# A change to a kernel

A Trainium2 kernel in raw Bass. Each change is traced through the code before it is run; then its result is given, and at the end why.

## The inputs

From the reference program:

~~~python
D_MODEL = 1024
BATCH = 1
SEQ = 512
DEPTH = 1
MLA_HEADS = 8
MLA_NOPE = 64
MLA_ROPE = 32
MLA_QK = MLA_NOPE + MLA_ROPE
MLA_V = 64
Q_LORA = 256
KV_LORA = 128
ROPE_THETA = 10000.0
Q_BLOCK = 128
RWKV_HEADS = 8
RWKV_HEAD = 64
RWKV_WIDTH = RWKV_HEADS * RWKV_HEAD
DECAY_LORA = 64
AAA_LORA = 64
GATE_LORA = 128
RWKV_SLAB = 3 * RWKV_WIDTH + DECAY_LORA + AAA_LORA + GATE_LORA
GN_EPS = 64e-5
IN_SIZES = (Q_LORA, KV_LORA, MLA_ROPE, RWKV_SLAB, D_MODEL, D_MODEL)
D_IN = sum(IN_SIZES)
N_EXPERTS = 32
TOP_K = 4
D_FF = D_MODEL
SWIGLU_LIMIT = 7.0
SWIGLU_ALPHA = 1.702
EXPERT_BLOCK = 128
NORM_EPS = 1e-6
kernel_name = 'hybrid_mla_rwkv7_moe_adaln'
~~~

The reference program's inputs, by name, type and shape:

~~~text
x: float32 [1, 512, 1024]
c: float32 [1, 1024]
positions: int32 [1, 512]
ada_w: float32 [1, 1024, 6144]
ada_b: float32 [1, 6144]
norm_mix_w: float32 [1, 1024]
norm_ffn_w: float32 [1, 1024]
w_in: float32 [1, 1024, 4256]
q_a_norm_w: float32 [1, 256]
w_q_up: float32 [1, 256, 768]
kv_a_norm_w: float32 [1, 128]
w_kv_up: float32 [1, 128, 1024]
q_norm_w: float32 [1, 96]
k_norm_w: float32 [1, 96]
w_o_mla: float32 [1, 512, 1024]
rwkv_mu: float32 [1, 1792]
rwkv_w0: float32 [1, 512]
rwkv_w2: float32 [1, 64, 512]
rwkv_a0: float32 [1, 512]
rwkv_a2: float32 [1, 64, 512]
rwkv_g2: float32 [1, 128, 512]
rwkv_k_k: float32 [1, 512]
rwkv_k_a: float32 [1, 512]
rwkv_r_k: float32 [1, 8, 64]
rwkv_ln_w: float32 [1, 512]
rwkv_ln_b: float32 [1, 512]
rwkv_w_o: float32 [1, 512, 1024]
w_out: float32 [1, 1024, 1024]
w_router: float32 [1, 1024, 32]
b_router: float32 [1, 32]
w_gate_up: float32 [1, 32, 1024, 2048]
b_gate_up: float32 [1, 32, 2048]
w_down: float32 [1, 32, 1024, 1024]
b_down: float32 [1, 32, 1024]
~~~

## The kernel

This version passes the check below. Parts that the changes do not touch are left out, as marked.

~~~python
import math
from contextlib import ExitStack
import concourse.bass as bass
from concourse import mybir
F32 = mybir.dt.float32
F32R = mybir.dt.float32r
BF16 = mybir.dt.bfloat16
I32 = mybir.dt.int32
U32 = mybir.dt.uint32
ALU = mybir.AluOpType
ACT = mybir.ActivationFunctionType
AX_X = mybir.AxisListType.X
P = 128
SEQ, D = 512, 1024
SBUF_END = 229344
NT, KD = SEQ // P, D // P
# ... lines 17 to 28 left out
N_EXP, TOP_K, D_FF = 32, 4, 1024
# ... lines 30 to 38 left out
LEAST_JOBS, MOST_JOBS = N_EXP, N_EXP + (SEQ * TOP_K) // (96 + 1)
# ... lines 40 to 54 left out
    def at(self, name):
        return self.sem, self.value[name]
# ... lines 57 to 88 left out
    chunk, at = (OA, OB)[j // KD], slice(P * (j % KD), P * (j % KD) + P)
# ... lines 90 to 125 left out
        vec = g.steps(ctx, "a_vec", ["rows", "zero", "cols", "cond", "rstd", "mod", "w_hi", "mcol", "gain"]
                      + [x for k in ks for x in [f"hx{k}"] + ([f"w_lo{k // 2}"] if k % 2 else [])])
# ... lines 128 to 290 left out
        for at in (slice(0, 64), slice(64, P)):
# ... lines 292 to 327 left out
def phase_project(nc, g):
    with ExitStack() as ctx:
        tile = ([P, SEQ], F32)
        (g.w_hi, g.wa, g.sg, g.not_mu, g.ka, g.rn) = g.sb(ctx, w_hi=([P, 3, KD, P], F32R), wa=tile, sg=tile, not_mu=([P, NMU], F32), ka=tile, rn=([P, P], F32))
        quarter = lambda buf, i: buf[:, 2 * i:2 * i + 2, :].rearrange("p a (b n) -> p (a b) n", n=SEQ)
        sw, al, rk = quarter(g.x, 0), quarter(g.x, 1), quarter(g.mod, 0)
        csum, ew = quarter(g.mod, 1)[:, 0:2, :], quarter(g.mod, 1)[:, 2:4, :]
# ... lines 335 to 362 left out
        vec = g.steps(ctx, "b_vec", names("hl{}", KD) + ["not_mu", "w0", "w1", "w2", "l0", "l1"] + [x for i in f4 for x in (f"r{i}", f"w{i + 3}")] + ["late0"]
                      + [x for i in f4 for x in [f"k{i}", f"kk0{i}"] + ([f"w{i + 7}"])] + ["late1", "gain2"] + decay_names(0) + decay_names(1)
                      + ["nm", "rn", "w11", "v0"] + names("kk{}", 4) + forms(0) + ["wm"] + forms(1) + ["v1"] + decay_names(2) + forms(2) + ["v2", "v3"]
                      + decay_names(3) + forms(3) + names("bv{}", 4))
# ... lines 367 to 372 left out
        def _(sp):
# ... lines 374 to 392 left out
            for j, last in enumerate(("late0", "gain2")):
                sp.wait_ge(*vec.at(last))
# ... lines 395 to 708 left out
        vec = g.steps(ctx, "c_vec", vec_names)
# ... lines 710 to 1052 left out
def phase_mla(nc, g):
    with ExitStack() as ctx:
# ... lines 1055 to 1078 left out
        vec = g.steps(ctx, "d_vec", ["ones"] + names("yn{}", FT)
                      + [x for t in ts for x in [f"{n}{t}" for n in ("red", "c1_", "s2_", "c2_", "s1_", "o1_", "o2_", "rk", "k0_", "k1_", "kr_")]
                         + ([f"tq{t - 1}0", f"tq{t - 1}1", f"fr{t - 1}", f"fs{t - 1}"] if 0 < t < NT - 1 else []) + [f"rq{t}"]]
                      + ["mx0", "ng0", "mx1", "ng1", "tq30", "tq31", "fr2", "fs2", "fr3", "fs3"]
                      + [x for u in units for x in ([f"ov{u - 3}"] if u >= 3 else []) + ([f"mx{u}", f"ng{u}"] if u >= 2 else []) + ([f"rs{u - 1}"] if u else [])
                         + ([f"wl{AHEAD_AT.index(u - 1)}"] if u - 1 in AHEAD_AT else [])] + [f"rs{len(units) - 1}", f"ov{len(units) - 3}", f"ov{len(units) - 2}", f"ov{len(units) - 1}"])
# ... lines 1085 to 1096 left out
        last = len(units) - 1
# ... lines 1098 to 1106 left out
        def _(te):
# ... lines 1108 to 1179 left out
            for u in units:
                if 2 < u + 2 <= last:
# ... lines 1182 to 1185 left out
            values(last)
            te.wait_ge(*vec.at(f"ov{last}"))
# ... lines 1188 to 1197 left out
        def _(sc):
# ... lines 1199 to 1261 left out
            probs_copy(last)
# ... lines 1263 to 1266 left out
        def _(ve):
# ... lines 1268 to 1343 left out
            inverse(last)
            output(last - 2)
            output(last - 1)
            output(last)
def phase_output(nc, g):
    with ExitStack() as ctx:
# ... lines 1350 to 1368 left out
        vec = g.steps(ctx, "e_vec", names("ol{}", FT) + [f"wl{O_AHEAD}"] + names("yl{}", FT) + [x for j in js[O_AHEAD + 1:KD + O_AHEAD] for x in [f"wl{j}"] + ([f"p{j // 4 - 1}"] if j in (6, 10) else [])]
                      + [x for i in ks for x in [f"ob{i}"] + ([f"wl{KD + O_AHEAD + i}"] if O_AHEAD + i < KD else [])]
                      + [x for i in range(4) for x in (f"ga{2 * i}", f"ga{2 * i + 1}", f"p{i + 2}")] + both + names("s{}", 8)[1:] + ["p9", "p10"] + evens)
# ... lines 1372 to 1375 left out
        def _(sp):
# ... lines 1377 to 1379 left out
            for i, s, last in ((OA, pe, "oa7"), (OB, pe, "ob7"), (GA, vec, "p1"), (GA + 1, vec, "p3"), (GB, vec, "p5")):
                sp.wait_ge(*s.at(last))
# ... lines 1382 to 1593 left out
class Turns:
# ... lines 1595 to 1606 left out
    def again(self):
        self.done = 0
    def at(self, name, turn):
        return self.sem, self.n * turn + (self.n + self.place[name])
    def before(self, name, turn):
        return self.sem, self.n * turn + self.place[name]
G, CAP = 3, 96
SLOTS, UP, DOWN = 12, 8, 4
SPARE = SLOTS - UP
BLOCKS = SEQ // CAP + 1
# ... lines 1617 to 1622 left out
def load_bias(g, eng, e):
    eng.dma_start(g.bias_row[0:1, :], g.bias_rows[e, :]).then_inc(g.row_in, 16)
def gather_rows(g, po, at):
    po.indirect_dma_start(out=g.x_slot[0:CAP, :], out_offset=None, in_=g.h2_rows[:, :], in_offset=bass.IndirectOffsetOnAxis(ap=at, axis=0),
                          bounds_check=SEQ - 1, oob_is_err=False).then_inc(g.x_in, 16)
def add_rows(g, po, at, sem):
    po.indirect_dma_start(out=g.out[0], out_offset=bass.IndirectOffsetOnAxis(ap=at, axis=0), in_=g.y[0:CAP, :], in_offset=None,
                          bounds_check=SEQ - 1, oob_is_err=False, compute_op=ALU.add).then_inc(sem, 16)
def phase_route(nc, g):
    with ExitStack() as ctx:
# ... lines 1633 to 1665 left out
        vec = g.steps(ctx, "f_vec", ["ss"] + [f"h{k}" for k in ks[0::2]] + ["rstd", "merge", "c", "lgT", "lg0", "lg"]
                      + names("max{}", NT) + names("mi{}", NT) + ["idx", "neg", "choice", "mask", "mask2", "later4",
                         "home", "over", "b0", "b1", "b2", "b3", "b4", "part", "whole", "spread", "home_at", "base", "extra", "rank", "placed", "place", "place_i", "slot_i", "job_i", "slot_f", "job_f"]
# ... lines 1669 to 1693 left out
        def _(po):
            po.memset(g.in_slot[:, :, CAP:P].bitcast(F32), 0.0).then_inc(*pool("no_slot"))
# ... lines 1696 to 1700 left out
            gather_rows(g, po, g.row_of[0:CAP, 0:1])
# ... lines 1702 to 1798 left out
        def _(ve):
# ... lines 1800 to 1836 left out
            then(ve.tensor_scalar(block_sum[:, :], counts, float(CAP), 1.0, ALU.is_gt, ALU.add), "b0")
            for i in range(1, BLOCKS - 1):
                then(ve.scalar_tensor_tensor(block_sum[:, :], counts, float(CAP * (i + 1)), block_sum[:, :], ALU.is_gt, ALU.add), f"b{i}")
            ve.wait_ge(*pe.at("rank"))
            in_expert = ps[1][:, 0:N_EXP * NT].rearrange("p (t e) -> p t e", t=NT)
            then(ve.tensor_scalar(part, in_expert, 1.0 / CAP, 0.5 / CAP - 0.5, ALU.mult, ALU.add), "part")
            then(ve.tensor_scalar(whole, part, ROUND, ROUND, ALU.add, ALU.subtract), "whole")
            each = lambda row: row.unsqueeze(1).broadcast_to([P, NT, N_EXP])
            then(ve.scalar_tensor_tensor(part, whole, float(P - CAP), in_expert, ALU.mult, ALU.add), "spread")
# ... lines 1846 to 1859 left out
            for h in range(2):
                at, n = slice(8 * h, 8 * h + 8), 8
                ve.tensor_tensor(g.in_slot[:, at, 0:CAP], g.iota_row[:, 0:CAP].unsqueeze(1).broadcast_to([P, n, CAP]), slot_f[:, at].unsqueeze(2).broadcast_to([P, n, CAP]),
# ... lines 1863 to 1895 left out
def phase_experts(nc, g):
    with ExitStack() as ctx:
        (g.xT, g.bias_part, g.aT, g.row, g.tick, g.last_quarter, g.biased) = g.sb(ctx, xT=([P, KD, CAP], F32), bias_part=([P, 2, 512], F32), aT=([P, KD, CAP], F32), row=([P, 1], I32), tick=([P, 3], F32),
# ... lines 1899 to 1904 left out
        act = Turns(g.sem(ctx, "m_act"), ["aT", "quarter", "xh", "gc0", "gc1", "gc2", "y"])
        vec = Turns(g.sem(ctx, "m_vec"), ["aT", "ad0", "ad1", "ad2", "uc0", "ac0", "uc1", "ac1", "uc2", "ac2", "row", "xl", "share", "goal", "yw", "y"])
        pool = Turns(g.sem(ctx, "m_pool"), ["spread"])
# ... lines 1908 to 1911 left out
        ticked = g.sem(ctx, "ticked")
        x_in, y_out = g.x_in, g.sem(ctx, "y_out")
# ... lines 1914 to 1923 left out
        out_set = g.sem(ctx, "out_set")
# ... lines 1925 to 1930 left out
        def last_job(eng):
            return eng.value_load(g.table[0:1, 0:1], min_val=LEAST_JOBS - 1, max_val=MOST_JOBS - 1)
# ... lines 1933 to 1947 left out
        def _(sp):
# ... lines 1949 to 1955 left out
            last = last_job(sp)
# ... lines 1957 to 1960 left out
            for i, (t, n) in enumerate(bias_units[NT:]):
                sp.wait_ge(*first_vec.at(f"xb{NT + i}"))
                sp.dma_start(g.out[0, P * t:P * t + P, :], g.x[:, t, :]).then_inc(out_set, 16)
# ... lines 1964 to 1968 left out
            with sp.Fori(1, KEPT_TURN) as turn:
# ... lines 1970 to 1972 left out
            with sp.Fori(KEPT_TURN + 1, last) as turn:
                e, after = expert(sp, turn), expert(sp, turn + 1)
                loads(turn, bass.ds(e, 1), bass.ds(after, 1))
            e = expert(sp, last)
            sp.wait_ge(g.row_in, 16 * last + 32)
            for q in range(DOWN):
                sp.wait_ge(*was_used(UP + q, last))
# ... lines 1980 to 1982 left out
        def _(te):
            def features(i):
                for j in range(4):
                    k = 4 * i + j
                    mm = te.transpose(turn_bank[i][:, CAP * j:CAP * j + CAP], g.x_slot[0:CAP, P * k:P * k + P], g.ident[0:CAP, 0:CAP])
                return mm
            def up(s, k, raw=g.w_raw):
                first, last = k == 0, k == UP - 1
                for r in range(G):
                    for c in range(G):
                        at = slice(STRIP * c, STRIP * c + STRIP)
                        te.matmul(up_bank[r][at, :], g.xT[:, k, at], raw[:, s, 512 * r:512 * r + 512], start=first, stop=last)
                    mm = te.matmul(up_bank[r][CAP:P, :], g.xT[:, k, STRIP * r:STRIP * r + STRIP], raw[:, s, 512 * G:2048], start=first, stop=last)
                return mm
            def down(s, q):
                for r in range(2):
                    first, last, k = q == 0 and r == 0, q == DOWN - 1 and r == 1, 2 * q + r
                    for j in range(G):
                        for c in range(G):
                            at = slice(STRIP * c, STRIP * c + STRIP)
                            te.matmul(down_bank[j][at, 0:256], g.aT[:, k, at], g.w_raw[:, s, 1024 * r + 256 * j:1024 * r + 256 * j + 256], start=first, stop=last)
                        mm = te.matmul(down_bank[j][CAP:P, 0:256], g.aT[:, k, STRIP * j:STRIP * j + STRIP], g.w_raw[:, s, 1024 * r + 256 * G:1024 * r + 1024],
                                       start=first, stop=last)
                return mm
            def activations_turned(turn, marks):
                te.wait_ge(*vec.before("ac1", turn))
                te.wait_ge(*act.before("xh", turn))
                for b in range(G):
                    if b == 2:
                        te.wait_ge(*vec.before("ac2", turn))
                        te.wait_ge(*vec.before("xl", turn))
# ... lines 2014 to 2024 left out
            last = last_job(te)
# ... lines 2026 to 2048 left out
            def job(turn, loaded, from_kept=0):
                pe.again()
                te.wait_ge(*vec.before("ad2", turn))
                te.wait_ge(*act.before("xh", turn))
# ... lines 2053 to 2066 left out
                te.wait_ge(*act.before("y", turn))
                te.wait_ge(*vec.before("y", turn))
# ... lines 2069 to 2072 left out
            with te.Fori(0, KEPT_TURN) as turn:
                job(turn, loaded)
            job(KEPT_TURN, loaded, KEPT)
            with te.Fori(KEPT_TURN + 1, last) as turn:
                job(turn, loaded_later)
            activations_turned(last, last_pe)
            te.wait_ge(*last_act.at("aT"))
            te.wait_ge(*last_vec.at("aT"))
            te.wait_ge(*act.before("y", last))
            te.wait_ge(*vec.before("y", last))
            for q in range(DOWN):
                te.wait_ge(last_in[q], 16)
                mm = down(UP + q, q)
            mm.then_inc(*last_pe("d"))
        @block.scalar
        def _(sc):
            def features_copy():
                for k in range(4):
                    mm = sc.activation(g.xT[:, k, :], turn_bank[0][:, CAP * k:CAP * k + CAP], ACT.Identity, scale=g.mod_cols[:, 1, k:k + 1], bias=g.mod_cols[:, 0, k:k + 1])
                return mm
            def turned_copy():
                sc.activation(g.aT[:, 0:4, :], turn_bank[0][:, :].rearrange("p (k n) -> p k n", k=4)[:, :, 0:CAP], ACT.Copy, scale=1.0 / ALPHA)
                both = turn_bank[0][:, :].rearrange("p (b r n) -> p r b n", b=2, r=2)
                return sc.activation(g.aT[:, 6:8, 0:2 * STRIP].rearrange("p r (b n) -> p r b n", b=2), both[:, :, :, CAP:P], ACT.Copy, scale=1.0 / ALPHA)
            def quarter():
                return sc.copy(g.bias[CAP:P, :, :], g.last_quarter[CAP:P, :].unsqueeze(1).broadcast_to([STRIP, G, 512]))
            def gated(b):
                gate = g.biased[:, b, :].rearrange("p (n a) -> p n a", a=2)[:, :, 0]
                return sc.activation(gated_c[:, b, :], gate, ACT.Silu, scale=ALPHA)
            def rows():
                for j in range(G):
                    mm = sc.copy(g.y[STRIP * j:STRIP * j + STRIP, 256 * G:D], down_bank[j][CAP:P, 0:256])
                return mm
            last = last_job(sc)
            sc.wait_ge(*first_pe.at("xt0"))
            features_copy().then_inc(*first_act("xh"))
            sc.wait_ge(*first_pe.at("wT"))
            for t in ts:
                mm = sc.copy(g.wT[N_EXP * t:N_EXP * t + N_EXP, :], down_bank[2][0:N_EXP, P * t:P * t + P])
            mm.then_inc(*first_act("wT"))
            sc.wait_ge(*pool.credit())
            quarter().then_inc(*act.first("quarter"))
            load_bias(g, sc, slice(1, 2))
            sc.wait_ge(*first_pe.at("xt2"))
            features_copy().then_inc(*act.first("xh"))
            for b in range(G):
                sc.wait_ge(*vec.before(f"ad{b}", 0))
                gated(b).then_inc(*act.first(f"gc{b}" if b < G - 1 else "y"))
            with sc.Fori(0, last) as turn:
                sc.wait_ge(*pe.at("tr0", turn))
                turned_copy().then_inc(*act("aT"))
                sc.wait_ge(*pool.at("spread", turn))
                sc.wait_ge(*vec.before("ad2", turn))
                quarter().then_inc(*act("quarter"))
                load_bias(g, sc, bass.ds(expert(sc, turn + 2), 1))
                sc.wait_ge(*pe.at("xt0", turn))
                features_copy().then_inc(*act("xh"))
                sc.wait_ge(*vec.before("ac2", turn))
                for b in range(G):
                    sc.wait_ge(*vec.at(f"ad{b}", turn))
                    gated(b).then_inc(*act(f"gc{b}"))
                sc.wait_ge(*vec.at("share", turn))
                sc.wait_ge(*done(DOWN_DONE, turn))
                rows().then_inc(*act("y"))
            sc.wait_ge(*last_pe.at("tr0"))
            turned_copy().then_inc(*last_act("aT"))
            sc.wait_ge(*last_vec.at("share"))
            sc.wait_ge(*last_pe.at("d"))
            rows().then_inc(*last_act("y"))
        @block.gpsimd
        def _(po):
            def tick(i):
                po.tensor_tensor(g.tick[:, i:i + 1], g.ones[:, 0:1], g.ones[:, 0:1], ALU.mult).then_inc(ticked, 1)
            def spread():
                po.partition_broadcast(g.bias[:, :, :].rearrange("p b n -> p (b n)"), g.bias_row[0:1, 0:512 * G])
                return po.partition_broadcast(g.last_quarter[:, :], g.bias_row[0:1, 512 * G:])
            last = last_job(po)
            po.wait_ge(g.row_in, 16)
            spread().then_inc(*pool.credit())
            po.wait_ge(*first_vec.at("y"))
            add_rows(g, po, g.row_of[0:CAP, JOBS - 1:JOBS], y_out)
            po.wait_ge(*first_pe.at("xt1"))
# ... lines 2155 to 2176 stand in the diff
        def _(ve):
            def features_copy():
                for k in range(4, KD):
                    mm = ve.tensor_scalar(g.xT[:, k, :], turn_bank[1][:, CAP * (k - 4):CAP * (k - 4) + CAP], g.mod_cols[:, 1, k:k + 1], g.mod_cols[:, 0, k:k + 1], ALU.mult, ALU.add)
                return mm
            def turned_copy():
                one = turn_bank[1][:, 0:256].rearrange("p (r n) -> p r n", r=2)
                ve.tensor_scalar(g.aT[:, 4:6, :], one[:, :, 0:CAP], 1.0 / ALPHA, None, ALU.mult)
                return ve.tensor_scalar(g.aT[:, 6:8, 2 * STRIP:CAP], one[:, :, CAP:P], 1.0 / ALPHA, None, ALU.mult)
            def added(b):
                return ve.tensor_tensor(g.biased[:, b, :], up_bank[b][:, :], g.bias[:, b, :], ALU.add)
            def clipped(b):
                ups = g.biased[:, b, :].rearrange("p (n a) -> p n a", a=2)[:, :, 1]
                return ve.tensor_scalar(up_c[:, b, :], ups, LIMIT + 1.0, 1.0 - LIMIT, ALU.min, ALU.max)
            def activated(b):
                out = act_out[:, b, :].rearrange("p (r n) -> p n r", r=2)
                halves = lambda x: x[:, b, :].rearrange("p (n r) -> p n r", r=2)
                return ve.scalar_tensor_tensor(out, halves(gated_c), GATED_MAX, halves(up_c), ALU.min, ALU.mult)
            def share(job):
                return ve.tensor_scalar(g.prob_now[:, :], g.prob_of[:, job], 0, None, ALU.add)
            def goal(job):
                return ve.tensor_scalar(g.row_now[:, :], g.row_of[:, job], 0, None, ALU.add)
            def shared(at, rows):
                return ve.scalar_tensor_tensor(g.y[0:CAP, at], rows, g.prob_now[0:CAP, 0:1], gate[0:CAP, at], ALU.mult, ALU.mult)
            def wide_rows():
                for j in range(G):
                    mm = shared(slice(256 * j, 256 * j + 256), down_bank[j][0:CAP, 0:256])
                return mm
            def turned_rows():
                at = slice(256 * G, D)
                return shared(at, g.y[0:CAP, at])
            def biased(i, t, n):
                at = slice(512 * n, 512 * n + 512)
                ve.tensor_tensor(g.bias_part[:, i % 2, :], down_bank[i % G][:, :], gate[:, at], ALU.mult).then_inc(*first_vec(f"gb{i}"))
                ve.wait_ge(*first_vec.at(f"gb{i}"))
                ve.tensor_tensor(g.x[:, t, at], g.x[:, t, at], g.bias_part[:, i % 2, :], ALU.add).then_inc(*first_vec(f"xb{i}"))
            last = last_job(ve)
            ve.memset(g.unused[:, 2:3], 0.0).then_inc(ticked, 1)
            ve.memset(g.y[0:CAP, :], 0.0).then_inc(*first_vec("y"))
            ve.wait_ge(*first_pe.at("xt1"))
            features_copy().then_inc(*first_vec("xl"))
            def biases(group):
                for i, (t, n) in list(enumerate(bias_units))[G * group:G * group + G]:
                    ve.wait_ge(*first_pe.at(f"bd{group}"))
                    if i >= 2:
                        ve.wait_ge(*first_vec.at(f"xb{i - 2}"))
                    biased(i, t, n)
            biases(0)
            biases(1)
            ve.wait_ge(*act.before("quarter", 0))
            ve.wait_ge(used[UP - 1], 1)
            for b in range(G):
                added(b).then_inc(*vec.first(f"ad{b}"))
            for b in range(G):
                ve.wait_ge(*act.before(f"gc{b}", 0))
                clipped(b).then_inc(*vec.first(f"uc{b}"))
                ve.wait_ge(*vec.before(f"uc{b}", 0))
                activated(b).then_inc(*vec.first(f"ac{b}"))
            ve.wait_ge(*pe.credit())
            features_copy().then_inc(*vec.first("y"))
            biases(2)
            with ve.Fori(0, last) as turn:
                ve.wait_ge(*pe.at("tr1", turn))
                turned_copy().then_inc(*vec("aT"))
                ve.wait_ge(*act.at("quarter", turn))
                ve.wait_ge(*done(UP_DONE, turn))
                for b in range(G):
                    added(b).then_inc(*vec(f"ad{b}"))
                for b in range(G):
                    ve.wait_ge(*act.at(f"gc{b}", turn))
                    clipped(b).then_inc(*vec(f"uc{b}"))
                    ve.wait_ge(*vec.at(f"uc{b}", turn))
                    activated(b).then_inc(*vec(f"ac{b}"))
                ve.wait_ge(*pe.at("xt1", turn))
                ve.tensor_scalar(g.row[:, :], g.row_of[:, bass.ds(turn + 3, 1)], 0, None, ALU.add).then_inc(*vec("row"))
                features_copy().then_inc(*vec("xl"))
                ve.wait_ge(y_out, 16 * turn + 16)
                share(bass.ds(turn, 1)).then_inc(*vec("share"))
                goal(bass.ds(turn, 1)).then_inc(*vec("goal"))
                ve.wait_ge(*vec.at("share", turn))
# ... lines 2257 to 2263 left out
            ve.wait_ge(y_out, 16 * last + 16)
            share(bass.ds(last, 1)).then_inc(*last_vec("share"))
            goal(bass.ds(last, 1)).then_inc(*last_vec("goal"))
# ... lines 2267 to 2272 left out
def decoder_layer(nc, a, out):
    with ExitStack() as ctx:
# ... lines 2275 to 2342 left out
        with ExitStack() as moe:
            assert SBUF_END - nc.sbuf_bytes_remaining == ring_at
            (g.w_space, g.bias, g.b_down, g.job_of, g.table, g.prob_of, g.row_of, g.place_i, g.prob, g.wT, g.weight, g.unused, g.x_slot, g.y, g.row_now,
             g.prob_now, g.bias_row) = g.sb(
                moe, w_space=([P, SLOTS, 2048], F32), bias=([P, G, 512], F32), b_down=([P, D], F32), job_of=([P, JOBS], F32),
                table=([1, JOBS + 1], I32), prob_of=([P, JOBS], F32), row_of=([P, JOBS], I32), place_i=([P, NT * TOP_K], I32), prob=([P, NT, TOP_K], F32),
                wT=([P, P], F32), weight=([P, NT, N_EXP], F32), unused=([P, 8], F32), x_slot=([P, D], F32), y=([P, D], F32), row_now=([P, 1], I32),
                prob_now=([P, 1], F32), bias_row=([1, 2 * D_FF], F32))
            g.h2_out, g.bias_out, g.row_in = g.sem(moe, "h2_out"), g.sem(moe, "bias_out"), g.sem(moe, "row_in")
# ... lines 2352 to 2375 left out
~~~

## The check

Each version is built for the chip and then run in the instruction-level simulator with its race detector on. The run must end, and the outputs must be finite and agree with the reference within bounds. A version can fail by a data race, a semaphore race, a deadlock, NaN or inf, wrong values, a read of memory that it has not written, or a refusal by the build. The simulator fills memory that was never written with NaN and refuses most reads of bytes that still belong to an earlier tile. The race detector takes semaphore waits and drains, with what follows from them, as order. Queue order serves between TensorE's matmuls and transposes, except in the row-tile case below; on another engine it does not order a compute instruction's write after an earlier compute instruction's read, whatever the distance. It also counts as data races, when nothing orders them, two engines on one PSUM bank and 32-partition quadrant, reads included; two matmuls from different row tiles of one tiling mode into one bank and quadrant; and two Pool instructions in which different Q7 cores both read or both write the same 16 partitions, the cores being counted from each operand's start partition. A wait on an engine's compute instruction covers its earlier compute instructions. Most reads of SBUF or PSUM bytes last written under another tensor's name are refused, padding included.

## Change 1, to the kernel above

~~~diff
--- before.py
+++ after.py
@@ -2155,22 +2155,34 @@
             gather_rows(g, po, g.row_of[0:CAP, 1:2])
             po.wait_ge(*pe.credit())
             gather_rows(g, po, g.row_of[0:CAP, 2:3])
-            with po.Fori(0, last) as turn:
+            def turn_of_rows(turn):
                 po.wait_ge(g.row_in, 16 * turn + 32)
                 po.wait_ge(*vec.before("ad2", turn))
                 po.wait_ge(*act.before("quarter", turn))
-                po.wait_ge(ticked, 3 * turn + 1)
+                spread().then_inc(*pool("spread"))
+                po.wait_ge(*vec.at("row", turn))
+                gather_rows(g, po, g.row[0:CAP, 0:1])
+                po.wait_ge(*vec.at("y", turn))
+                add_rows(g, po, g.row_now[0:CAP, 0:1], y_out)
+            po.wait_ge(out_set, 16 * NT)
+            for turn in range(LEAST_JOBS - 1):
+                pool.again()
+                turn_of_rows(turn)
+            with po.Fori(LEAST_JOBS - 1, last) as turn:
+                pool.again()
+                po.wait_ge(g.row_in, 16 * turn + 32)
+                po.wait_ge(*vec.before("ad2", turn))
+                po.wait_ge(*act.before("quarter", turn))
+                po.wait_ge(ticked, 3 * turn + 1 - 3 * (LEAST_JOBS - 1))
                 tick(2)
                 spread().then_inc(*pool("spread"))
                 po.wait_ge(*vec.at("row", turn))
-                po.wait_ge(ticked, 3 * turn + 2)
+                po.wait_ge(ticked, 3 * turn + 2 - 3 * (LEAST_JOBS - 1))
                 tick(0)
                 gather_rows(g, po, g.row[0:CAP, 0:1])
                 po.wait_ge(*vec.at("y", turn))
                 tick(1)
-                po.wait_ge(out_set, 16 * NT)
                 add_rows(g, po, g.row_now[0:CAP, 0:1], y_out)
-            po.wait_ge(out_set, 16 * NT)
             po.wait_ge(*last_vec.at("y"))
             add_rows(g, po, g.row_now[0:CAP, 0:1], last_stored)
         @block.vector
~~~

### Trace

1. The diff, hunk by hunk.
 - A helper `turn_of_rows(turn)` is added. It has the waits on `row_in`, `vec.before("ad2")` and `act.before("quarter")`, the `spread()`, the gather into `g.x_slot` and the add into `g.out[0]`. It has no ticks.
 - `po.wait_ge(out_set, 16 * NT)` now stands once, ahead of every turn. It leaves the loop body and the tail.
 - A Python loop over `range(LEAST_JOBS - 1)` emits static turns, each with `pool.again()`.
 - The dynamic loop now starts at `LEAST_JOBS - 1`, and its `ticked` values are shifted down by `3 * (LEAST_JOBS - 1)`.
 - No buffer, bank or shape changes.

2. Do the turns still cover 0 to last-1? `LEAST_JOBS` is `N_EXP` = 32, so the static turns are 0..30. The dynamic ones are 31..last-1, and the tail handles `last`. `value_load` gives `last` a minimum of `LEAST_JOBS - 1` = 31, so the static part never runs past it. With last = 40 there are 31 + 9 = 40 turns, as `Fori(0, last)` gave. With last = 31 the dynamic loop is empty and the tail adds job 31. Counts agree with the other engines. How `Fori` treats an empty range is not printed; the earlier code never had an empty one on this engine.

3. `ticked` by hand. The vector memset gives 1. The static turns leave it there.
 - Turn 31: the first wait is 3·31+1-93 = 1, and `tick(2)` gives 2. The second wait is 2, then `tick(0)` gives 3 and `tick(1)` gives 4.
 - Turn 32: the waits are 4 and 5, and the value ends at 7.
 - Turn 39: the first wait is 25, and 1 + 3·8 = 25.
 Can other increments meet a wait? At turn 31 no tick has been issued before the wait for 1, so only the memset meets it. At later turns every tick up to the value is needed. Other readers of `ticked` could only be in left-out lines; none is printed.

4. `pool("spread")` and `again()`. The printed `again` sets `self.done = 0`, and `pool` has one name. Each static turn resets and increments once, and so does the dynamic body. `pool.at("spread", turn)` is 1·turn + 1 + 0 above a credit of 1: turn 0 waits for 1 + (place). The name's place may be offset in left-out lines, but the number of increments per turn remains exactly one, so the target that passed earlier is reached by the same increment.

5. Did the ticks order anything that the static turns lose? First `g.bias` and `g.last_quarter`. Spread t writes both. Their readers are scalar's `quarter()` and vector's `added(b)`. Spread t waits `vec.before("ad2", t)` and `act.before("quarter", t)`, both kept, so earlier readers and scalar's write of `g.bias[CAP:P]` are finished. Write after write between spread t-1 and spread t: scalar's quarter waited `pool.at("spread", t-1)`, so waiting for that quarter covers spread t-1. Its first broadcast is covered as an earlier instruction of that engine.

6. `g.bias_row`. Scalar issues `load_bias` only after `pool.at("spread", turn)`, so the overwrite follows the read. Spread t waits `row_in` at 16t+32: for t=0 that is the first load plus the prologue's, and for t=30 it is 512, which is 32 loads (2 + 30). Each load is issued after the earlier spread, which had waited for the preceding full count. The intermediate counts of two DMAs therefore do not mix.

7. `g.row` and `g.x_slot`. Gather t waits `vec.at("row", t)`, and vector wrote `row` after `pe.at("xt1", t)`, so the transposes are done reading `x_slot`. Is `g.row` rewritten while gather t still reads its indices? The next write follows `pe.at("xt1", t+1)`, whose transposes consume what gather t delivers. The PE's wait on `x_in` is in left-out lines, but the diff leaves it untouched. It needs completion of that gather, which was the data dependency before as well. `tick(0)` came before the gather and had no part in its completion.

8. `g.row_now`, `g.y`, `g.out`. Add t waits `vec.at("y", t)`. Vector got there only after `y_out` reached 16t+16, which is the zero add plus adds 0..t-1. At t=0 that is 16, at t=15 it is 256, at t=30 it is 496. So add t-1 has landed before `share` and `goal` rewrite their columns and before add t issues. The Trainium skill's page on DMA says accumulating DMAs to the same bytes must wait for the earlier one's semaphore; that chain supplies it without any tick.

9. Q7 cores. Removing the ticks removes Pool writes to `g.tick` and reads of `g.ones`. The neighbours are now the two broadcasts followed by a gather, then an add. The broadcasts write different tensors, as before. The gather's and add's index columns start at partition 0. Between consecutive turns the waits of step 5 intervene. The prologue gathers and the final add have no tick near them either, and each is closed by its own wait. The first dynamic turn's `tick(2)` follows static turn 30 and touches a column nothing has written.

10. The moved `out_set` wait: can it form a cycle? SP's last stores wait `first_vec.at("xb7")` for i=3, which comes from `biases(2)` before vector's `Fori`. What vector needs before it is `act.before("quarter", 0)`, `used[UP - 1]`, the `gc` values, `pe.credit()` and `bd2`. Scalar's prologue needs `pool.credit()`, given by the first spread, which is earlier on Pool. Gathers 1 and 2 and the zero add are also issued before the new wait. Scalar's first need for `spread` of turn 0 is inside its own `Fori`, after its prologue. `first_pe` marks belong to code outside the PE's repeated `job`. The PE and SP prologue lines are left out, so a hidden need for turn 0 of Pool cannot be excluded, yet the printed chain closes entirely in prologues.

11. Does the wait still protect `g.out`? It demands 64, which is 4 stores of 16, before add 0, and program order on Pool holds it for all later adds and for the tail. The tail therefore loses nothing.

12. Legality. Static turns use plain integers in waits and the same operands as before. The shifted expression is never below 1, since the loop starts at 31. No new SBUF is taken.

13. Weighing. Count, order and coverage all hold. The riskiest new access is the tickless `add_rows` into `g.out`; it is closed by `ve.wait_ge(y_out, 16 * turn + 16)` together with the early `out_set` wait. Residual doubt lies in the possibly empty dynamic loop and the unseen prologues. The forecast is a pass.

Verdict before the run: it passes the check (chance of passing: 81 in 100).

### Result

The version deadlocked.

~~~text
DeadlockException: Deadlock detected!
simulate(): machine quiescent with 5 timeline(s) still parked — deadlock:
  The program has branches, so an instruction said to be still to come may never run.
  Core 0: PL is stuck at I-9166 (RegisterAlu, just before kernel.py:2145): m_vec (Sem175) is 512 and must be >= 523. Everything found on this core that adds to it has run; DVE I-9346 (TensorScalarPtr, kernel.py:2212) is the last in program order.
  Core 0: ACT is stuck at I-9379 (EventSemaphore, just after kernel.py:2104): barrier_Pool_Activation_PE_DVE_SP_release (Sem97) is 0 and must be >= 1. PL I-9388 (EventSemaphore) would add 4, but comes 15 instructions after I-9166, where PL is stuck.
  Core 0: DVE is stuck at I-9383 (EventSemaphore, just after kernel.py:2212): barrier_Pool_Activation_PE_DVE_SP_release (Sem97) is 0 and must be >= 1. PL I-9388 (EventSemaphore) would add 4, but comes 15 instructions after I-9166, where PL is stuck.
  Core 0: PE is stuck at I-9381 (EventSemaphore, just after kernel.py:2004): barrier_Pool_Activation_PE_DVE_SP_release (Sem97) is 0 and must be >= 1. PL I-9388 (EventSemaphore) would add 4, but comes 15 instructions after I-9166, where PL is stuck.
  Core 0: SP is stuck at I-9373 (UnconditionalBranch, just after kernel.py:1622): last_stored (Sem193) is 0 and must be >= 16. PL I-9182 (DMACopy, kernel.py:1629) would add 16, but comes 11 instructions after I-9166, where PL is stuck.
~~~

## Trying a fix

PL waits for `m_vec` >= 523 and finds 512. `vec` has 16 names, so 512 is 16·31+16: the prologue and vector turns 0 to 30, hence `last` = 31. The target is `vec.at("row", 31)`: 16·31+16+11 = 523. Pool has therefore entered `with po.Fori(LEAST_JOBS - 1, last) as turn:` at 31 although 31 to 31 is empty; the body runs once before the bound takes effect. The other engines' parked barrier waits and SP's missing `last_stored` increment follow from that. The new lower bound set it off. A repair must give the dynamic loop at least one real turn. Ending the static part one turn earlier does so for every permitted `last`; the `ticked` shifts must follow that start. No other printed loop starts at the minimum of `last`.

~~~diff
--- before.py
+++ after.py
@@ -2166,17 +2166,17 @@
                 add_rows(g, po, g.row_now[0:CAP, 0:1], y_out)
             po.wait_ge(out_set, 16 * NT)
-            for turn in range(LEAST_JOBS - 1):
+            for turn in range(LEAST_JOBS - 2):
                 pool.again()
                 turn_of_rows(turn)
-            with po.Fori(LEAST_JOBS - 1, last) as turn:
+            with po.Fori(LEAST_JOBS - 2, last) as turn:
                 pool.again()
                 po.wait_ge(g.row_in, 16 * turn + 32)
                 po.wait_ge(*vec.before("ad2", turn))
                 po.wait_ge(*act.before("quarter", turn))
-                po.wait_ge(ticked, 3 * turn + 1 - 3 * (LEAST_JOBS - 1))
+                po.wait_ge(ticked, 3 * turn + 1 - 3 * (LEAST_JOBS - 2))
                 tick(2)
                 spread().then_inc(*pool("spread"))
                 po.wait_ge(*vec.at("row", turn))
-                po.wait_ge(ticked, 3 * turn + 2 - 3 * (LEAST_JOBS - 1))
+                po.wait_ge(ticked, 3 * turn + 2 - 3 * (LEAST_JOBS - 2))
                 tick(0)
                 gather_rows(g, po, g.row[0:CAP, 0:1])
~~~

Static turns become 0 to 29 and the loop starts at 30, below the minimum 31 of `last`, so it always has a real turn. At turn 30 the `ticked` waits are 1 and 2, met by the memset and `tick(2)`; turn 31, if present, starts at 4. With `last` = 31 Pool then reaches its tail add. The static turns ran to the end before the hang. The remaining risk is a race that only a completed run reports. Chance of passing: 90 in 100.

The patched version passed the check.

The pass bears out that Pool hung in the body of an empty dynamic loop; the patched version was not run on a chip. It cures the fault and gives up only the tickless form of turn 30. "A repair must give the dynamic loop at least one real turn" is too strong: skipping the loop at equality would also serve. "No other printed loop starts at the minimum" guesses at `KEPT_TURN`, whose value is left out.

## Why change 1 failed

The rule that decides the case is that the body of a `Fori` whose end is held in a register, as `last` is here, runs although start equals end. It comes from the deadlock message and not from the printed code; likely the test stands at the bottom. Before the change `Fori(0, last)`, with `last` at least 31, always had at least 31 trips. A chip running this emitted loop would hang too (not run); the Trainium skill's page on debugging hangs lists unsatisfiable waits as a cause.

The trace in hindsight. Step 2 went wrong. It found the exact case: "With last = 31 the dynamic loop is empty and the tail adds job 31", then "How `Fori` treats an empty range is not printed; the earlier code never had an empty one on this engine." It assumed zero trips and moved on; step 13 kept this only as residual doubt. The printed `min_val=LEAST_JOBS - 1` allows an end equal to the new start. Following a body trip at that value would have met the wait for "row", which vector never supplies, since its tail marks `last_vec`. The patched version starts one turn below that minimum.

Step 4 left the place of the name open: names count from 1, as the message's target for "row" shows, so `pool.at("spread", turn)` is turn + 2, met by one credit and turn + 1 spreads. Its conclusion holds for real turns, here 0 to 30; the extra trip at turn 31 adds a spread that no other engine counts. Step 13's "Count, order and coverage all hold" is false for the same reason. Step 11's claim that the tail loses nothing is sound for `out_set`, but Pool never reached the tail.

To carry over. When leading turns are peeled off a dynamic `Fori`, compare the new start with the smallest value the end register may hold; if they can be equal, trace one trip of the body at that value against the final semaphore counts of the other engines.
